# A change to a kernel

A Trainium2 kernel in raw Bass. Each change is traced through the code before it is run; then its result is given, and at the end why.

## The inputs

From the reference program:

~~~python
D_MODEL = 1024
BATCH = 1
SEQ = 256
DEPTH = 1
CHUNK = 64
N_META = 16
Q_BLOCK = 128
HEAD_DIM = 64
N_HEADS_FOX = 8
N_HEADS_SB = 8
WIDTH_FOX = N_HEADS_FOX * HEAD_DIM
WIDTH_SB = N_HEADS_SB * HEAD_DIM
D_FF = 2816
CONV_WIDTH = 3
EPS = 1e-6
SPLIT_SIZES = (WIDTH_FOX, WIDTH_FOX, WIDTH_FOX, N_HEADS_FOX,
               WIDTH_SB, WIDTH_SB, WIDTH_SB, D_MODEL, D_MODEL)
PROJ_WIDTH = sum(SPLIT_SIZES)
SPLIT_POINTS = tuple(sum(SPLIT_SIZES[:i + 1]) for i in range(len(SPLIT_SIZES) - 1))
PLE_DIM = 256
N_DIFF_HEADS = 8
DIFF_HEAD_DIM = 64
DIFF_V_DIM = 2 * DIFF_HEAD_DIM
N_RET_HEADS = 4
RET_KEY_DIM = 128
RET_VAL_DIM = 2 * RET_KEY_DIM
D_FF_2 = 4 * D_MODEL
RET_CHUNK = 128
DIFF_QK_W = N_DIFF_HEADS * 2 * DIFF_HEAD_DIM
DIFF_V_W = N_DIFF_HEADS * DIFF_V_DIM
RET_QK_W = N_RET_HEADS * RET_KEY_DIM
RET_V_W = N_RET_HEADS * RET_VAL_DIM
D_IN = sum(IN_SPLITS)
_drawn_inputs = setup_inputs
def setup_inputs(seed=0):
    out = dict(first_inputs(seed))
    for name, value in second_inputs(seed + 1).items():
        if name != "x":
            out[name + "_2"] = value
    return out
def setup_inputs(seed=0):
    import zlib
    import numpy as np
    out = dict(_drawn_inputs(seed))
    spreads = {}
    factors = {'conv_b': 3.039,
     'g_mix_2': 5.298,
     'lam_q1_2': 200.0,
     'lam_k1_2': 5.993,
     'lam_q2_2': 40.84,
     'lam_k2_2': 23.877,
     'g_diff_sub_2': 190.3,
     'g_ret_sub_2': 37.996,
     'g_mlp_2': 13.837,
     'g_ple_2': 200.0,
     'w_ple_gate_2': 31.568,
     'p_2': 8.0,
     'w_ple_2': 8.0}
    for name, (base, spread) in spreads.items():
        noise = np.random.default_rng([zlib.crc32(name.encode()), seed]).standard_normal(out[name].shape)
        drawn = base * np.exp(spread * noise) if base else spread * noise
        out[name] = __import__('jax').numpy.asarray(drawn.astype(out[name].dtype))
    for name, factor in factors.items():
        out[name] = (out[name] * factor).astype(out[name].dtype)
    return out
~~~

## The kernel

This version passes the check below. Parts that the changes do not touch are left out, as marked.

~~~python
from contextlib import ExitStack
import numpy as np
import concourse.bass as bass
from concourse import mybir
P = 128
F32 = mybir.dt.float32
F32R = mybir.dt.float32r
ALU = mybir.AluOpType
ACT = mybir.ActivationFunctionType
AX = mybir.AxisListType
EXP_SET = "natural_log_exp_and_others"
SIG_SET = "sigmoid_and_others"
GELU_SET = "gelu_apprx_tanh_and_others"
NM = 16
L = 272
T0 = 14
LQ = L - T0
S = 256
KT = 8
# ... lines 20 to 23 left out
BIG = 2.0 ** 108
# ... lines 25 to 59 left out
DIFF_AT = [6, 10, 14, 18, 24, 28, 34, 38]
DIFF_AV = [7, 7, 9, 9, 9, 9, 9, 9]
RET_AT = [64, 64, 66, 66]
SILU_AT = [81 + 3 * m for m in range(8)]
C_IDENT, C_NEGU = 0, 128
# ... lines 65 to 71 left out
COL_BF, COL_GDIFF, COL_GRET, COL_EPS = 56, 57, 58, 66
# ... lines 73 to 78 left out
def program(nc, wts, xT, cst, fcst, lamv, pT, out):
    ctx = ExitStack()
    with ctx:
        def sb(name, shape, dt=F32):
            return ctx.enter_context(nc.sbuf_tensor(name, shape, dt))
        def sem(name):
            return ctx.enter_context(nc.semaphore(name))
        raw = sb("raw", [P, NRAW, 1024])
        wh = sb("wh", [P, NHL, 1024], F32R)
        wl = sb("wl", [P, NHL, 1024], F32R)
        xc = sb("xc", [P, KT + KT * L])
        g0 = xc[:, 0:KT]
        hT = xc[:, KT:KT + KT * L].rearrange("p (k t) -> p k t", k=KT)
        xnh = sb("xnh", [P, KT, L], F32R)
        xnl = sb("xnl", [P, KT, L], F32R)
        a1h = sb("a1h", [P, KT, LQ], F32R)
        a1l = sb("a1l", [P, KT, LQ], F32R)
        a2h = sb("a2h", [P, KT, S], F32R)
        a2l = sb("a2l", [P, KT, S], F32R)
        qk = sb("qk", [P, 16, L])
        va = sb("va", [P, 12, 512])
        gt = sb("gt", [P, 16, LQ])
        gr = sb("gr", [P, KT, S])
        work = sb("work", [P, 8, 418])
        tmpb = sb("tmpb", [P, 6, L])
        rb = sb("rb", [P, 2, L])
        small = sb("small", [P, 64])
        smallh = sb("smallh", [P, 2, 64])
# ... lines 107 to 112 stand in the diff
        fcol = ccol[:, COL_F:COL_F + 8 * KT].rearrange("p (k c) -> p k c", k=KT)
        negr = sb("negr", [P, 128], F32R)
        neg1r = sb("neg1r", [P, 128], F32R)
        SB_AH = lambda h: a1h[:, 0:4, :].rearrange("p a b -> p (a b)")[:, 418 * (h % 2):418 * (h % 2) + 418]
        SB_AL = lambda h: a1l[:, 0:4, :].rearrange("p a b -> p (a b)")[:, 418 * (h % 2):418 * (h % 2) + 418]
        lamb = gr[:, 0, :].rearrange("p (a b) -> p a b", a=4)
        kb = gr[:, 1:7, :].rearrange("p a b -> p (a b)").rearrange("p (m t) -> p m t", m=4)
        bank = [ctx.enter_context(nc.psum_tensor(f"bank{i}", [P, 512], F32)) for i in range(8)]
        ident = csb[:, C_IDENT:C_IDENT + 128]
        ones = onesb[:, :]
# ... lines 123 to 127 left out
        eps = ccol[:, COL_EPS:COL_EPS + 1]
        b8 = ccol[0:8, COL_BF:COL_BF + 1]
        nc_sb = tmpb[0:8, 5, :]
        s_raw = [sem(f"s_raw{i}") for i in range(NRAW)]
        s_x = [sem("s_x0"), sem("s_x1")]
        s_h0, s_h1, s_l0, s_l1 = sem("s_h0"), sem("s_h1"), sem("s_l0"), sem("s_l1")
        s_col, s_cst, s_lam, s_p, s_out = sem("s_col"), sem("s_cst"), sem("s_lam"), sem("s_p"), sem("s_out")
        s_init, s_pad = sem("s_init"), sem("s_pad")
        s_hi, s_hid, s_lo, s_blk = sem("s_hi"), sem("s_hid"), sem("s_lo"), sem("s_blk")
        s_sqa, s_sqd, s_sq, s_sqp = sem("s_sqa"), sem("s_sqd"), sem("s_sq"), sem("s_sqp")
        s_sum, s_ln, s_rs = sem("s_sum"), sem("s_ln"), sem("s_rs")
        s_xhi, s_xlo = sem("s_xhi"), sem("s_xlo")
        s_meta, s_vm = sem("s_meta"), sem("s_vm")
        s_rtc0 = sem("s_rtc0")
        s_va, s_evA, s_evD = sem("s_va"), sem("s_evA"), sem("s_evD")
        s_fgh, s_fgl, s_fgp, s_fgs = sem("s_fgh"), sem("s_fgl"), sem("s_fgp"), sem("s_fgs")
        s_fa, s_fd, s_selr = sem("s_fa"), sem("s_fd"), sem("s_selr")
        s_mb, s_mtr, s_md, s_me = sem("s_mb"), sem("s_mtr"), sem("s_md"), sem("s_me")
        s_z, s_ab, s_ex, s_lg, s_sp, s_mk = (sem(f"s_{n}") for n in ("z", "ab", "ex", "lg", "sp", "mk"))
        s_cum, s_e, s_emk, s_av, s_ohi, s_olo = (sem(f"s_{n}") for n in ("cum", "e", "emk", "av", "ohi", "olo"))
        s_fb, s_fm, s_fe, s_fn = (sem(f"s_{n}") for n in ("fb", "fm", "fe", "fn"))
        s_ft, s_fx1, s_fx0 = sem("s_ft"), sem("s_fx1"), sem("s_fx0")
        s_fz, s_fq = sem("s_fz"), sem("s_fq")
        s_gs = sem("s_gs")
        s_negr, s_ahi, s_alo = sem("s_negr"), sem("s_ahi"), sem("s_alo")
        s_m1, s_m3, s_m3d = sem("s_m1"), sem("s_m3"), sem("s_m3d")
        s_mt, s_an, s_hd = sem("s_mt"), sem("s_an"), sem("s_hd")
        s_rtc, s_u = sem("s_rtc"), sem("s_u")
        s_cv, s_ca, s_cb, s_gl, s_gv = (sem(f"s_{n}") for n in ("cv", "ca", "cb", "gl", "gv"))
# ... lines 157 to 163 stand in the diff
        s_rqa, s_pt = sem("s_rqa"), sem("s_pt")
        s_sg, s_sm, s_sh, s_yr = sem("s_sg"), sem("s_sm"), sem("s_sh"), sem("s_yr")
        s_x2, s_ph, s_pl, s_pp, s_rl, s_zq, s_x3 = (sem(f"s_{n}") for n in ("xm2", "ph", "pl", "pp", "rl", "zq", "x3"))
        s_gq, s_gg, s_gm, s_xf, s_y, s_yd, s_sqf, s_yt = (sem(f"s_{n}") for n in ("gq", "gg", "gm", "xf", "y", "yd", "sqf", "yt"))
        s_oa, s_od = sem("s_oa"), sem("s_od")
# ... lines 169 to 185 left out
        B_S2, B_T2, B_O2 = (3, 4), 5, (6, 7)
        RET_SUM = lambda h: bank[B_S2[0] if h % 2 else B_T2][:, 0:S]
        VR_BANK = ((0, 1), (2, 5))
        W_OUT_BANK = lambda m: m if m < 7 else 4
        p_in = va[:, 0, :].rearrange("p (k t) -> p k t", k=2)
# ... lines 191 to 196 stand in the diff
        r_tok0 = smallh[:, 0, 16:22]
        R_AT = ((0, 128), (128, 128), (NM, 128), (NM + 128, 128), (S, NM), (0, NM))
        GATE_BANK, B_GS = (1, 3, 4, 5, 7, 4, 5, 7), 6
        YT = lambda b, half: bank[2 * b + half]
        r_fin = small[:, 56:58]
        def tensor_engine(e):
            def mm(o, lhsT, rhs, start, stop):
                return e.matmul(o, lhsT, rhs, start=start, stop=stop, skip_group_check=True)
            def warm(n, b):
                for _ in range(n):
                    mm(bank[b][:, 0:P], ones, ones, True, True)
# ... lines 208 to 245 left out
            def values(i0, banks, starts, inst, meta=None, pump=None, m0=0, vh=xnh, vl=xnl):
                for q in range(4):
# ... lines 248 to 250 left out
                    for kk in range(2):
# ... lines 252 to 259 left out
                        for b, c0 in zip(banks, starts):
                            mm(bank[b][:, :], vh[:, k, c0:c0 + 128], mh, k == 0, False)
                            mm(bank[b][:, :], vh[:, k, c0:c0 + 128], ml, False, False)
# ... lines 263 to 265 left out
                        if meta is not None:
                            e.wait_ge(s_meta, 4 * k + 2 + (2 if m0 == 0 else 0))
                            mm(bank[meta][:, :], a1h[:, k, m0:m0 + 128], mh, k == 0, False)
                            t = mm(bank[meta][:, :], a1h[:, k, m0:m0 + 128], ml, False, k == KT - 1)
# ... lines 270 to 275 left out
            def input_sum(n):
                if n == 6:
                    e.wait_ge(s_sq, 3)
                    mm(bank[7][:, 0:L], ones, qk[:, 0, :], True, True).then_inc(s_sum, 1)
# ... lines 280 to 476 left out
            mm(bank[7][:, 0:LQ], ones, qk[:, 9 + 7 % 4, 0:LQ], False, True).then_inc(s_sum, 1)
# ... lines 478 to 483 left out
            def up_sum(k):
                if k < 4:
# ... lines 486 to 488 left out
                    mm(bank[4][:, 0:LQ], ones, qk[:, 8 + k, 0:LQ], k == 0, False)
            group(B_FF, [bank[b][:, 0:LQ] for b in range(3)], 0, LQ, N_UP1, A1H, A1L, after=up_sum)
            e.wait_ge(s_sq, 3 + 2)
            mm(bank[4][:, 0:LQ], ones, qk[:, 12, 0:LQ], False, True).then_inc(s_sum, 1)
# ... lines 493 to 520 left out
            for k in (6, 7):
                e.wait_ge(s_sqa, 20 + k + 1)
                mm(bank[0][:, 0:S], ones, qk[:, k, 0:S], k == 6, False)
            e.wait_ge(s_sq, 5 + 5)
            mm(bank[0][:, 0:S], ones, qk[:, 5, 0:S], False, True).then_inc(s_sum, 1)
# ... lines 526 to 528 left out
            def value_root(n):
                if n == 3:
                    e.wait_ge(s_pp, 4)
                    e.wait_ge(s_sq, 10 + 3)
                    mm(bank[2][:, 0:S], ones, qk[:, 8, 0:S], True, False).then_inc(s_sum, 1)
            e.wait_ge(s_an, 8 + 2)
            values(B_V2, (3, 4), (0, 128), N_IN2, vh=a2h, vl=a2l)
            e.wait_ge(s_an, 16)
            values(B_V2 + 4, (6, 7), (0, 128), N_IN2, vh=a2h, vl=a2l, pump=value_root)
# ... lines 538 to 551 left out
            def diff_turn(h):
# ... lines 553 to 557 left out
                e.transpose(tb_[:, 0:128], ee[:, 0:128], ident)
                e.transpose(tb_[:, 128:256], ee[:, 128:256], ident)
                e.transpose(tb_[:, 256:384], ee[:, 256:384], ident).then_inc(s_dt, 1)
            def diff_av(h):
                par = h % 2
                o, at = bank[B_O2[par]], work[:, 4 * par + 3, 0:384]
                vh = lambda c: va[:, 2 * (h // 4) + c, (h % 4) * 128:(h % 4) * 128 + 128]
                e.wait_ge(s_dc, h + 1)
# ... lines 566 to 578 stand in the diff
                if h < 2:
                    e.wait_ge(s_dm, 5 * 7 + 4)
                else:
                    e.wait_ge(s_rp, h - 1)
                mm(s[:, 0:256], KR(h)[:, 0:128], QR(h), True, False)
                mm(s[:, 256:384], KR(h)[:, 128:256], QR(h)[:, 128:256], False, True).then_inc(s_rz, 1)
            def ret_av(h):
                par = h % 2
                o, p = bank[B_O2[par]], work[:, 4 * par, 0:384]
# ... lines 588 to 594 stand in the diff
                    v = lambda c, j=j: va[:, 4 + 2 * (h // 2) + c, (h % 2) * 256 + j * 128:(h % 2) * 256 + (j + 1) * 128]
                    mm(o[:, j * S:j * S + S], v(0), p[:, 0:256], j == 0, False)
                    t = mm(o[:, j * S + 128:j * S + S], v(1), p[:, 256:384], False, j == 1)
                t.then_inc(s_ro, 1)
            def ret_sum(h):
# ... lines 600 to 604 left out
                mm(RET_SUM(h), ones, qk[:, 8 + 2 * h, 0:S], True, True).then_inc(s_rss, 1)
            def pump2(p):
                for h in range(8):
                    j = p - DIFF_AT[h]
                    if j == 0:
                        diff_scores(h)
                    elif j == 5:
# ... lines 612 to 619 stand in the diff
                        ret_scores(h)
                    elif j == 2:
                        ret_av(h)
                    elif j == 5:
                        ret_sum(h)
# ... lines 625 to 633 left out
            for r in range(2):
# ... lines 635 to 639 left out
                values(B_VR + 4 * r, VR_BANK[r], (0, 128), N_IN2,
                       vh=a2h, vl=a2l, pump=lambda n: pump2(48 + 8 * r + n))
            for t in range(28, 52):
                proj2(t, B_GR + t - 28, 64 + 2 * (t - 28))
            A1 = (lambda k: a1h[:, k, 0:S]), (lambda k: a1l[:, k, 0:S])
            for m in range(8):
                for r, (ah, al) in enumerate((A1, (XH(0, S), XL(0, S)))):
                    b = (2 * m + r) % 8
                    if m == 0 and r == 0:
                        e.wait_ge(s_ya, 8)
# ... lines 650 to 663 left out
            for m in range(3, 8):
# ... lines 665 to 669 left out
                if m == 7:
                    e.wait_ge(s_sqp, Q_UP2 + 5)
                    mm(bank[7][:, 0:S], ones, qk[:, 2, 0:S], True, False)
                    e.wait_ge(s_sqa, 36 + 7)
                    mm(bank[7][:, 0:S], ones, qk[:, 3 + 6 % 4, 0:S], False, False)
            def up2_sum(k):
                if k == 3:
                    e.wait_ge(s_sqa, 36 + 8)
                    mm(bank[7][:, 0:S], ones, qk[:, 3 + 7 % 4, 0:S], False, True).then_inc(s_sum, 1)
# ... lines 679 to 691 left out
            def gate_sum():
                e.wait_ge(s_x3, 6)
                e.wait_ge(s_sq, 13 + 3)
                mm(bank[B_GS][:, 0:S], ones, qk[:, 0, 0:S], True, True).then_inc(s_sum, 1)
# ... lines 696 to 733 left out
        def scalar_engine(e):
            made = {"n": 0}
            def hi_to(n):
                for i in range(made["n"], min(n, N_BLOCKS)):
                    if not by_vector(i):
# ... lines 739 to 741 left out
                        e.activation(wh[:, i % NHL, :], raw[:, i % NRAW, :], ACT.Copy).then_inc(s_hi, 1)
                made["n"] = max(made["n"], n)
            def root(n, b, cols, width):
                r = rb[:, n % 2, 0:cols]
                e.wait_ge(s_sum, n + 1)
                e.activation(r, b, ACT.Ln, bias=eps, scale=1.0 / width).then_inc(s_ln, 1)
                e.wait_ge(s_ln, n + 1)
                e.activation(r, r, ACT.Exp, scale=-0.5).then_inc(s_rs, 1)
            e.preload_act_table_set(EXP_SET)
            def input_hi(k):
                e.wait_ge(s_x[X_PART[k]], 16)
                e.activation(xnh[:, k, :], hT[:, k, :], ACT.Identity, scale=g0[:, k:k + 1]).then_inc(s_xhi, 1)
            e.wait_ge(s_raw[0], 16)
            e.activation(wh[:, 0, 512:1024], raw[:, 0, 512:1024], ACT.Copy).then_inc(s_hi, 1)
# ... lines 756 to 758 left out
            for k in range(2, KT):
                input_hi(k)
                if k % 2:
                    hi_to((k + 1) // 2)
                    for i in (0, 2) if k == 3 else (k - 1,):
                        e.activation(qk[:, i, :], hT[:, i, :], ACT.Square).then_inc(s_sqa, 1)
# ... lines 765 to 770 left out
            e.activation(selr[:, :], csb[0:104, C_SEL:C_SEL + 8], ACT.Copy).then_inc(s_selr, 1)
            e.activation(negr[:, :], negu, ACT.Copy).then_inc(s_negr, 1)
            e.wait_ge(s_pad, 5)
            e.activation(fg[:, :, 0:8], fcol, ACT.Copy).then_inc(s_fgh, 1)
            def forget():
                w0 = work[0:8, 3, 0:L]
                e.wait_ge(s_fd, 1)
                e.activation(w0, work[0:8, 7, 0:L], ACT.Abs, bias=b8).then_inc(s_fa, 1)
                e.wait_ge(s_fa, 1)
                e.activation(w0, w0, ACT.Exp, scale=-1.0).then_inc(s_fa, 1)
# ... lines 781 to 813 left out
            def fox_exp(h):
# ... lines 815 to 818 left out
                for c, (a, b) in enumerate(CK):
                    e.activation(px[:, a:b], px[:, a:b], ACT.Exp, bias=nb[:, c:c + 1],
                                 accum_out=sm[:, c:c + 1]).then_inc(s_fe, 1)
# ... lines 822 to 866 left out
            def mix_hi(inst, m, dst):
# ... lines 868 to 871 left out
                e.activation(dst[:, m, :], tmpb[:, 2 * m % 6, 0:dst.shape[-1]], ACT.Copy).then_inc(s_xhi, 1)
            for m in range(8):
                hi_to(B_WO + m + 4)
                if m == 6:
                    e.wait_ge(s_p, 16)
                    for k in range(2):
                        e.activation(ph(k), p_in[:, k, :], ACT.Copy).then_inc(s_ph, 1)
# ... lines 879 to 884 left out
            for m in range(8):
# ... lines 886 to 890 left out
                e.activation(qk[:, 8 if m == 0 else 9 + m % 4, 0:LQ], bank[MIX_BANK[m]][:, 0:LQ], ACT.Square).then_inc(s_sqa, 1)
            root(1, bank[7][:, 0:LQ], LQ, 1024)
            def weighed_hi(k, dst, src, gcol):
                e.activation(dst, src, ACT.Identity, scale=ccol[:, gcol + k:gcol + k + 1]).then_inc(s_xhi, 1)
            def ple_out(q):
# ... lines 896 to 899 left out
                e.activation(gt[:, 2 * q:2 * q + 2, 0:S], bank[PLE_BANK[q]][:, 0:512].rearrange("p (j n) -> p j n", j=2),
                             ACT.Copy).then_inc(s_pp, 1)
            def residual_hi(n, n0, n1, gcol, dst):
                for k in range(KT):
# ... lines 904 to 909 left out
                    e.activation(qk[:, 8 + k, 0:n1 - n0], hT[:, k, n0:n1], ACT.Square).then_inc(s_sqa, 1)
            residual_hi(0, T0, L, COL_G2, a1h)
# ... lines 912 to 916 left out
            def z_hi(n, zi, src, done, freed):
# ... lines 918 to 920 left out
                e.activation(a2h[:, zi, :], src, ACT.Copy).then_inc(s_zh, 1)
            for j in range(FF1 + LAG1):
                if j < FF1:
                    for half in range(2):
# ... lines 925 to 932 left out
                        e.activation(tmpb[:, slot, 0:S], work[:, (2 * j + half) % 8, 2:2 + S], ACT.Identity,
                                     bias=ccol[:, c + 3:c + 4], scale=ccol[:, c + 2:c + 3]).then_inc(s_cv, 1)
                        if (j, half) == (0, 0):
                            e.preload_act_table_set(GELU_SET)
                        if half == 0 and j:
                            z_hi(j, (j - 1) % 4, tmpb[:, (2 * j - 1) % 6, 0:S], s_gv, down1(j - 5) if j >= 5 else None)
# ... lines 939 to 941 left out
                    g = tmpb[:, 2 * j % 6, 0:S]
# ... lines 943 to 947 left out
                elif j == FF1:
                    z_hi(j, (j - 1) % 4, tmpb[:, (2 * j - 1) % 6, 0:S], s_gv, down1(j - 5))
                if LAG1 <= j <= FF1 and j != FF1 - 1:
                    hi_to(down1(j - LAG1) + 4)
            for k in range(KT):
# ... lines 953 to 956 left out
                e.activation(qk[:, k, 0:S], FD(k), ACT.Square).then_inc(s_sqa, 1)
# ... lines 958 to 967 left out
            for j in range(2):
                e.wait_ge(s_lmd, j + 1)
                e.activation(small[:, 51 + j:52 + j], small[:, 49 + j:50 + j], ACT.Exp).then_inc(s_lma, 1)
            def diff_slope(h):
# ... lines 972 to 974 left out
                e.activation(work[:, 4 * (h % 2) + 2, 0:384], dist, ACT.Copy, scale=2.0 ** (-(h + 1))).then_inc(s_db, 1)
            def diff_exp(h):
# ... lines 977 to 979 left out
                for c in range(2):
                    ee = work[:, 4 * par + c, 0:384]
                    for j, (a, b) in enumerate(DK):
                        e.activation(ee[:, a:b], ee[:, a:b], ACT.Exp, bias=nb[:, 2 * c + j:2 * c + j + 1],
                                     accum_out=sm[:, 2 * c + j:2 * c + j + 1]).then_inc(s_de, 1)
            def diff_copy(h):
                e.wait_ge(s_dt, h + 1)
                if h >= 2:
                    e.wait_ge(s_do, h - 1)
# ... lines 989 to 1008 stand in the diff
                    e.activation(qk[:, 8 + 2 * h + j, 0:S], qk[:, 2 * h + j, 0:S], ACT.Square).then_inc(s_rq, 1)
            def ret_root(h):
                r = r_ret(h)
                e.wait_ge(s_rss, h + 1)
                if h >= 2:
                    e.wait_ge(s_rn, 2 * h - 2)
                e.activation(r, RET_SUM(h), ACT.Ln, bias=eps, scale=1.0 / 256).then_inc(s_rln, 1)
                e.wait_ge(s_rln, h + 1)
                e.activation(r, r, ACT.Exp, scale=-0.5).then_inc(s_rrs, 1)
            def silu_sigmoid(m):
# ... lines 1019 to 1021 left out
                e.activation(tmpb[:, m % 6, 0:S], gr[:, m, :], ACT.Sigmoid).then_inc(s_sg, 1)
            def silu_hi(m):
                e.wait_ge(s_sm, 2 * m + 2)
                e.activation(xnh[:, m, 0:S], tmpb[:, m % 6, 0:S], ACT.Copy).then_inc(s_sh, 1)
            def pump2(p):
                for h in range(8):
                    j = p - DIFF_AT[h]
                    a = j - DIFF_AV[h]
                    if j == 0:
                        diff_slope(h)
                    elif j == 2:
                        diff_exp(h)
                    elif j == 5 and h < 7:
# ... lines 1035 to 1043 stand in the diff
                for h in range(4):
                    j = p - RET_AT[h]
                    if j == 2:
                        ret_square(h)
                    elif j == 5:
                        ret_root(h)
                if p == 79:
# ... lines 1051 to 1086 left out
            for m in range(8):
# ... lines 1088 to 1090 left out
                weighed_hi(m, a1h[:, m, 0:S], xk(m), COL_GMLP)
                if m >= 5:
                    e.wait_ge(s_sqp, Q_UP2 + m - 4)
                e.activation(qk[:, 2 if m == 0 else 3 + m % 4, 0:S], xk(m), ACT.Square).then_inc(s_sqa, 1)
# ... lines 1095 to 1097 left out
            for j in range(FF2 + LAG2):
                if j < FF2:
                    if j > 1:
                        hi_to(up2(j) + 4)
                    x = tmpb[:, j % 6, 0:S]
                    e.wait_ge(s_rl, j + 1)
                    e.activation(x, x, ACT.Square).then_inc(s_zq, 1)
                if 0 < j <= FF2:
                    z_hi(FF1 + j, (j - 1) % 4, tmpb[:, (j - 1) % 6, 0:S], s_zq, down2(j - 5) if j >= 5 else None)
                if j >= LAG2:
                    hi_to(down2(j - LAG2) + 4)
            for m in range(8):
                e.wait_ge(s_x3, m + 1)
                weighed_hi(m, a1h[:, m, 0:S], xk(m), COL_GPLE)
                e.activation(qk[:, m, 0:S], xk(m), ACT.Square).then_inc(s_sqa, 1)
# ... lines 1113 to 1115 left out
            def gate_square(m):
# ... lines 1117 to 1119 left out
                e.activation(qk[:, 0 if m == 0 else 1 + m % 4, 0:S], xk(m), ACT.Square).then_inc(s_sqa, 1)
                e.activation(gr[:, m, :], xk(m), ACT.Identity, scale=ccol[:, COL_GFIN + m:COL_GFIN + m + 1]).then_inc(s_y, 1)
# ... lines 1122 to 1131 left out
            e.activation(r_fin, bank[B_GS][:, 0:2], ACT.Ln, bias=eps, scale=1.0 / 1024).then_inc(s_ln, 1)
            e.wait_ge(s_ln, 8)
            e.activation(r_fin, r_fin, ACT.Exp, scale=-0.5).then_inc(s_rs, 1)
            e.wait_ge(s_rs, 8)
            e.wait_ge(s_yt, 4)
            for b in range(2):
                e.activation(va[:, 2 * b, :], YT(b, 0)[:, :], ACT.Identity, scale=r_fin[:, b:b + 1]).then_inc(s_oa, 1)
        def vector_engine(e):
            made = {"n": 0}
            def lo_to(n):
                for i in range(made["n"], min(n, N_BLOCKS)):
# ... lines 1143 to 1151 left out
                    e.tensor_tensor(lo, src, hi.bitcast(F32), ALU.subtract).then_inc(s_lo, 1)
                made["n"] = max(made["n"], n)
            def low(lo, src, hi):
                return e.tensor_tensor(lo, src, hi.bitcast(F32), ALU.subtract)
            def weighed_lo(inst, k, lo, hi, src, gcol, cols=ccol):
                e.wait_ge(s_xhi, 8 * inst + k + 1)
                e.scalar_tensor_tensor(lo, src, cols[:, gcol + k:gcol + k + 1], hi.bitcast(F32), ALU.mult,
                                       ALU.subtract).then_inc(s_xlo, 1)
            e.memset(ones, 1.0).then_inc(s_init, 1)
            e.memset(a1h[:, :, 0:128].bitcast(F32), 0.0).then_inc(s_init, 1)
            def square_tree(k, n, cols, done):
                while n > 1:
                    n //= 2
                    e.tensor_tensor(qk[:, k:k + n, 0:cols], qk[:, k:k + n, 0:cols], qk[:, k + n:k + 2 * n, 0:cols],
                                    ALU.add).then_inc(s_sq, 1)
# ... lines 1167 to 1173 left out
            def half_lo(i, c, made_hi, done):
                e.wait_ge(made_hi, 1)
                e.tensor_tensor(wl[:, i, c:c + 512], raw[:, i, c:c + 512], wh[:, i, c:c + 512].bitcast(F32),
                                ALU.subtract).then_inc(done, 1)
# ... lines 1178 to 1199 left out
            def values_out(i0, n, dst, meta, banks, r, r_meta):
# ... lines 1201 to 1205 left out
                e.tensor_tensor(d, d, o[0:NM, :], ALU.add).then_inc(s_va, 1)
# ... lines 1207 to 1364 left out
            def mix(inst, m, n, oa, ob, ga, gb):
# ... lines 1366 to 1371 left out
                if m == 7:
                    e.wait_ge(s_m1, base + 16)
                    e.tensor_tensor(x1, x1, x2, ALU.add).then_inc(s_m3d, 1)
            def mix_lo(inst, m, hi, lo):
                e.wait_ge(s_xhi, 8 * inst + m + 1)
                low(lo[:, m, :], tmpb[:, 2 * m % 6, 0:lo.shape[-1]], hi[:, m, :]).then_inc(s_xlo, 1)
            for m in range(8):
                lo_to(B_WO + m + 4)
                if m == 7:
                    for k in range(2):
                        e.wait_ge(s_ph, k + 1)
                        low(pl(k), p_in[:, k, :], ph(k)).then_inc(s_pl, 1)
# ... lines 1384 to 1398 left out
            def add_normed(n, src, gcol, r, root, n0, n1, inst, gnext, hi, lo, between):
# ... lines 1400 to 1407 left out
                for k in range(KT + 1):
                    if k < KT - 1:
                        weigh(k + 1)
                    if k < KT:
                        e.wait_ge(s_an, 8 * n + k + 1)
                        e.scalar_tensor_tensor(h(k), x(k), 1.0, h(k), ALU.mult, ALU.add).then_inc(s_hd, 1)
# ... lines 1414 to 1421 left out
            def z_lo(n, zi, src):
                e.wait_ge(s_zh, n)
                low(a2l[:, zi, :], src, a2h[:, zi, :]).then_inc(s_zl, 1)
# ... lines 1425 to 1434 left out
            for j in range(FF1 + LAG1):
                if j < FF1:
                    for half in range(2):
# ... lines 1438 to 1443 left out
                        e.scalar_tensor_tensor(x, u[:, 1:1 + S], ccol[:, c + 1:c + 2], x, ALU.mult, ALU.add).then_inc(s_ca, 1)
# ... lines 1445 to 1447 left out
                        e.scalar_tensor_tensor(x, u[:, 0:S], ccol[:, c:c + 1], x, ALU.mult, ALU.add).then_inc(s_cb, 1)
# ... lines 1449 to 1456 left out
                elif j == FF1:
                    z_lo(j, (j - 1) % 4, tmpb[:, (2 * j - 1) % 6, 0:S])
# ... lines 1459 to 1462 left out
            for k in range(1, 6, 2):
                e.wait_ge(s_sqa, 20 + k + 1)
                e.tensor_tensor(qk[:, k, 0:S], qk[:, k, 0:S], qk[:, k - 1, 0:S], ALU.add).then_inc(s_sq, 1)
                if k > 1:
                    e.wait_ge(s_sq, 5 + k - 1)
                    e.tensor_tensor(qk[:, k, 0:S], qk[:, k, 0:S], qk[:, k - 2, 0:S], ALU.add).then_inc(s_sq, 1)
# ... lines 1469 to 1483 left out
            for b in range(2):
                e.tensor_tensor_reduce(tmpb[:, b, 0:128], rb[:, 0, b * 128:b * 128 + 128], ident, 1.0, 0.0, ALU.mult, ALU.add,
# ... lines 1486 to 1490 left out
            lam, gdiff = small[:, 48:49], small[:, 53:54]
            e.wait_ge(s_lam, 16)
            for j in range(2):
                e.tensor_tensor_reduce(lamb[:, 2 * j, :], lamb[:, 2 * j, :], lamb[:, 2 * j + 1, :], 1.0, 0.0, ALU.mult, ALU.add,
                                       small[:, 49 + j:50 + j]).then_inc(s_lmd, 1)
            e.wait_ge(s_lma, 2)
            e.tensor_tensor(lam, small[:, 51:52], small[:, 52:53], ALU.subtract).then_inc(s_lmd, 1)
            e.wait_ge(s_lmd, 3)
            e.tensor_scalar(lam, lam, 0.8 - 0.6, None, ALU.add).then_inc(s_lmd, 1)
            e.tensor_scalar(gdiff, ccol[:, COL_GDIFF:COL_GDIFF + 1], 1.0 - (0.8 - 0.6), None, ALU.mult).then_inc(s_lmd, 1)
            def diff_max(h):
                par = h % 2
                bias = work[:, 4 * par + 2, 0:384]
# ... lines 1504 to 1508 left out
                for c in range(2):
                    e.wait_ge(s_ds, 2 * h + c + 1)
                    for j, (a, b) in enumerate(DK):
                        e.tensor_tensor_reduce(work[:, 4 * par + c, a:b], bank[B_S2[c]][:, a:b], bias[:, a:b], 1.0, NEG,
                                               ALU.add, ALU.max, mx[:, 2 * c + j:2 * c + j + 1]).then_inc(s_dm, 1)
                e.wait_ge(s_dm, 5 * h + 4)
                e.tensor_scalar(nb, mx, -1.0, None, ALU.mult).then_inc(s_dm, 1)
            def diff_combine(h):
# ... lines 1517 to 1522 left out
                e.wait_ge(s_lmd, 4)
                e.tensor_scalar(sm[:, 2:4], sm[:, 2:4], lam, None, ALU.mult).then_inc(s_dn, 1)
                for j, (a, b) in enumerate(DK):
                    if j == 0:
                        e.wait_ge(s_dn, 6 * h + 2)
                    e.tensor_scalar(e1[:, a:b], e1[:, a:b], sm[:, 2 + j:3 + j], None, ALU.mult).then_inc(s_dn, 1)
                    e.wait_ge(s_dn, 6 * h + 3 + 2 * j)
                    e.scalar_tensor_tensor(e0[:, a:b], e0[:, a:b], sm[:, j:j + 1], e1[:, a:b], ALU.mult,
                                           ALU.subtract).then_inc(s_dn, 1)
            def diff_clamp(h):
# ... lines 1533 to 1555 stand in the diff
                e.wait_ge(s_cst, 16)
                if h >= 2:
                    e.wait_ge(s_ro, h - 1)
                else:
                    e.wait_ge(s_dt, 8)
                e.tensor_tensor(work[:, 4 * par, 0:384], bank[B_S2[par]][:, 0:384], decay[:, h, :], ALU.mult).then_inc(s_rp, 1)
            def ret_copy(h):
                e.wait_ge(s_ro, h + 1)
                e.wait_ge(s_ya, 2 * h + 2)
                e.tensor_copy(qk[:, 2 * h:2 * h + 2, 0:S],
                              bank[B_O2[h % 2]][:, 0:512].rearrange("p (j n) -> p j n", j=2)).then_inc(s_ry, 1)
            def ret_add(h):
                a = qk[:, 8 + 2 * h, 0:S]
                e.wait_ge(s_rq, 2 * h + 2)
                e.tensor_tensor(a, a, qk[:, 9 + 2 * h, 0:S], ALU.add).then_inc(s_rqa, 1)
# ... lines 1571 to 1577 left out
            def silu_mult(m):
                x = tmpb[:, m % 6, 0:S]
# ... lines 1580 to 1584 left out
            def silu_lo(m):
                e.wait_ge(s_sh, m + 1)
                low(xnl[:, m, 0:S], tmpb[:, m % 6, 0:S], xnh[:, m, 0:S]).then_inc(s_yr, 1)
            def pump2(p):
                for h in range(8):
                    j = p - DIFF_AT[h]
                    a = j - DIFF_AV[h]
                    if j == 1:
                        diff_max(h)
                    elif j == 3:
# ... lines 1595 to 1603 stand in the diff
                for h in range(4):
                    j = p - RET_AT[h]
                    if j == 0:
                        ret_decay(h)
                    elif j == 2:
                        ret_copy(h)
                    elif j == 3:
# ... lines 1611 to 1657 left out
            def mix_out(m):
                e.wait_ge(s_blk, B_WOUT2 + m + 1)
                e.tensor_tensor(xk(m), xk(m), bank[W_OUT_BANK(m)][:, 0:S], ALU.add).then_inc(s_x2, 1)
# ... lines 1661 to 1664 left out
            for m in range(8):
# ... lines 1666 to 1669 left out
                weighed_lo(N_UP2, m, a1l[:, m, 0:S], a1h[:, m, 0:S], xk(m), COL_GMLP)
            lo_to(B_FF2 + 5)
            for j in range(FF2 + LAG2):
                if j < FF2 and j > 1:
                    lo_to(up2(j) + 4)
                if j < FF2:
# ... lines 1676 to 1680 left out
                    e.scalar_tensor_tensor(tmpb[:, j % 6, 0:S], bank[j % 4][:, 0:S], 0.0, rb[:, 1, 0:S], ALU.max,
# ... lines 1682 to 1686 left out
            def block_out(m):
# ... lines 1688 to 1691 left out
                e.tensor_tensor(xk(m), xk(m), FD(m), ALU.add).then_inc(s_x3, 1)
# ... lines 1693 to 1702 left out
            def gate_root(m):
# ... lines 1704 to 1708 left out
                e.tensor_tensor(tmpb[:, m % 6, 0:S], bank[GATE_BANK[m]][:, 0:S], rb[:, 0, 0:S], ALU.mult).then_inc(s_gq, 1)
            def gate_add(m):
# ... lines 1711 to 1714 left out
                e.tensor_tensor(xk(m), xk(m), x, ALU.add).then_inc(s_xf, 1)
# ... lines 1716 to 1729 left out
        def gpsimd_engine(e):
            e.memset(a1h[:, :, 128:256].bitcast(F32), 0.0).then_inc(s_pad, 1)
# ... lines 1732 to 1739 left out
            for k in range(KT):
                e.wait_ge(s_xhi, k + 1)
                e.tensor_copy(a1h[:, k, 128:128 + NM], xnh[:, k, S:L]).then_inc(s_meta, 1)
                e.wait_ge(s_xlo, k + 1)
                e.tensor_copy(a1h[:, k, 192:192 + NM], xnl[:, k, S:L]).then_inc(s_meta, 1)
                e.tensor_copy(a1h[:, k, 0:NM], xnh[:, k, 0:NM]).then_inc(s_meta, 1)
                e.tensor_copy(a1h[:, k, 64:64 + NM], xnl[:, k, 0:NM]).then_inc(s_meta, 1)
# ... lines 1747 to 1765 left out
            def fox_meta(h):
# ... lines 1767 to 1771 left out
                e.tensor_copy(work[0:NM, 4 * par + 3, 0:2], small[0:NM, 16 + 2 * h:18 + 2 * h]).then_inc(s_fq, 1)
# ... lines 1773 to 1776 left out
            def mix_add(base, n):
                for m in range(7):
                    x1, x2 = tmpb[:, 2 * m % 6, 0:n], tmpb[:, (2 * m + 1) % 6, 0:n]
                    e.wait_ge(s_m1, base + 2 * m + 2)
                    e.tensor_tensor(x1, x1, x2, ALU.add).then_inc(s_m3, 1)
            def square_add(q0, acc, buf, n, cols, sq0):
                for m in range(1, n + 1):
                    e.wait_ge(s_sqa, sq0 + m + 1)
                    if m > 1:
                        e.wait_ge(s_sqp, q0 + m - 1)
                    e.tensor_tensor(qk[:, acc, 0:cols], qk[:, acc, 0:cols], qk[:, buf(m), 0:cols], ALU.add).then_inc(s_sqp, 1)
            mix_add(0, LQ)
# ... lines 1789 to 1798 stand in the diff
        def sync_engine(e):
            def load(i):
                if i >= NRAW:
                    e.wait_ge(s_lo, i - NRAW + 1)
                e.dma_start(raw[:, i % NRAW, :], wts[i]).then_inc(s_raw[i % NRAW], 16)
# ... lines 1804 to 1850 left out
def kernel(**inputs):
# ... lines 1852 to 1862 left out
    at = np.cumsum([0, 512, 512, 512, 8, 512, 512, 512, 1024, 1024])
    qa, ka, v_a, fa, qb, kb, v_b, ga, gb = (w_in[:, s:e] for s, e in zip(at[:-1], at[1:]))
# ... lines 1865 to 1874 left out
    at = np.cumsum([0, 1024, 1024, 1024, 512, 512, 1024, 1024, 1024, 1024])
    q2, k2, v2, qr, kr, vr, g_r, g_a2, g_r2 = (w2[:, s:e] for s, e in zip(at[:-1], at[1:]))
# ... lines 1877 to 1920 left out
~~~

## The check

Each version is built for the chip and then run in the instruction-level simulator with its race detector on. The run must end, and the outputs must be finite and agree with the reference within bounds. A version can fail by a data race, a semaphore race, a deadlock, NaN or inf, wrong values, a read of memory that it has not written, or a refusal by the build. The simulator fills memory that was never written with NaN and refuses most reads of bytes that still belong to an earlier tile.

## Change 1, to the kernel above

~~~diff
--- before.py
+++ after.py
@@ -107,6 +107,7 @@
         ccol = sb("ccol", [P, NCOL])
         csb = sb("csb", [P, NCST])
         onesb = sb("onesb", [P, 128])
+        dsm = sb("dsm", [P, 8, 6])
         cfh = a2h[0:104, :, :].rearrange("p a b -> p (a b)")[:, 0:L]
         selr = sb("selr", [104, 8], F32R)
         fg = a2l[:, 0:4, :].rearrange("p a (b c) -> p (a b) c", b=2)
@@ -157,7 +158,7 @@
         s_zh, s_zl, s_down = sem("s_zh"), sem("s_zl"), sem("s_down")
         s_lmd, s_lma = sem("s_lmd"), sem("s_lma")
         s_ds, s_db, s_dm, s_de, s_dn, s_dt, s_dc = (sem(f"s_{n}") for n in ("ds", "db", "dm", "de", "dn", "dt", "dc"))
-        s_do, s_dx, s_dsq, s_dss, s_dv, s_dl = (sem(f"s_{n}") for n in ("do", "dx", "dsq", "dss", "dv", "dl"))
+        s_do, s_dx, s_dsq, s_dbk, s_dv, s_dl = (sem(f"s_{n}") for n in ("do", "dx", "dsq", "dbk", "dv", "dl"))
         s_dp, s_dr, s_dw, s_dh, s_ya = (sem(f"s_{n}") for n in ("dp", "dr", "dw", "dh", "ya"))
         s_rz, s_rp, s_ro, s_ry, s_rq, s_rss, s_rln, s_rrs, s_rn = (
             sem(f"s_{n}") for n in ("rz", "rp", "ro", "ry", "rq", "rss", "rln", "rrs", "rn"))
@@ -191,6 +192,9 @@
         ph = lambda k: a2h[:, 4 + k, :]
         pl = lambda k: a2l[:, 4 + k, :]
         PLE_BANK = (5, 6, 1, 2)
+        d_ss = lambda h: dsm[:, h, 0:2]
+        d_v1 = lambda h: dsm[:, h, 2:4]
+        d_v2 = lambda h: dsm[:, h, 4:6]
         r_ret = lambda h: work[:, 4 * (h % 2) + 1, 0:S]
         MIX_BANK = (0, 1, 2, 3, 4, 5, 6, 4)
         r_tok = small[:, 58:60]
@@ -566,13 +570,18 @@
                 if h < 2:
                     e.wait_ge(s_va, 12)
                 else:
-                    e.wait_ge(s_dr, 2 * (h - 2) + 1)
-                mm(o[:, 0:S], vh(0), at[:, 0:256], True, False)
-                mm(o[:, 128:S], vh(1), at[:, 256:384], False, True).then_inc(s_do, 1)
-            def diff_sum(h):
+                    e.wait_ge(s_dx, h - 1)
+                mm(o[:, 0:128], at[:, 0:128], vh(0), True, True)
+                mm(o[:, 128:S], at[:, 128:256], vh(0), True, False)
+                mm(o[:, 128:S], at[:, 256:384], vh(1), False, True).then_inc(s_do, 1)
+            def diff_back(h):
                 o = bank[B_O2[h % 2]]
-                e.wait_ge(s_dsq, h + 1)
-                mm(o[:, S:2 * S], ones, qk[:, 8 + h, 0:S], False, True).then_inc(s_dss, 1)
+                e.wait_ge(s_dr, 3 * h + 3)
+                if h >= 2:
+                    e.wait_ge(s_dh, h - 1)
+                    e.wait_ge(s_ya, h - 1)
+                e.transpose(o[:, S:S + 128], qk[:, h, 0:128], ident)
+                e.transpose(o[:, S + 128:2 * S], qk[:, h, 128:S], ident).then_inc(s_dbk, 1)
             def ret_scores(h):
                 s = bank[B_S2[h % 2]]
                 e.wait_ge(*ev2(23))
@@ -588,7 +597,7 @@
                 e.wait_ge(s_rp, h + 1)
                 if h < 2:
                     e.wait_ge(*ev2(27))
-                    e.wait_ge(s_dr, 2 * (6 + par) + 1)
+                    e.wait_ge(s_ya, 7 + par)
                 else:
                     e.wait_ge(s_ry, h - 1)
                 for j in range(2):
@@ -612,8 +621,8 @@
                         diff_turn(h)
                     elif j == DIFF_AV[h]:
                         diff_av(h)
-                    elif j == DIFF_AV[h] + 4:
-                        diff_sum(h)
+                    elif j == DIFF_AV[h] + 8:
+                        diff_back(h)
                 for h in range(4):
                     j = p - RET_AT[h]
                     if j == 0:
@@ -989,20 +998,22 @@
                 e.activation(work[:, 4 * (h % 2) + 3, 0:384], bank[B_T2][:, 0:384], ACT.Copy).then_inc(s_dc, 1)
             def diff_square(h):
                 e.wait_ge(s_dx, h + 1)
-                e.activation(qk[:, 8 + h, 0:S], qk[:, h, 0:S], ACT.Square, scale=2.0 ** -10).then_inc(s_dsq, 1)
+                for b in range(2):
+                    c = slice(b * 128, b * 128 + 128)
+                    e.activation(qk[:, 8 + h, c], qk[:, h, c], ACT.Square, scale=2.0 ** -10,
+                                 accum_out=d_ss(h)[:, b:b + 1]).then_inc(s_dsq, 1)
             def diff_logs(h):
-                v1, v2 = tmpb[:, h % 6, 0:S], qk[:, 8 + h, 0:S]
                 e.wait_ge(s_dv, 2 * h + 1)
-                e.activation(v1, v1, ACT.Ln, bias=eps, scale=2.0 ** 13).then_inc(s_dl, 1)
+                e.activation(d_v1(h), d_v1(h), ACT.Ln, bias=eps, scale=2.0 ** 13).then_inc(s_dl, 1)
                 e.wait_ge(s_dv, 2 * h + 2)
-                e.activation(v2, v2, ACT.Ln, scale=2.0 ** -50).then_inc(s_dl, 1)
+                e.activation(d_v2(h), d_v2(h), ACT.Ln, scale=2.0 ** -50).then_inc(s_dl, 1)
             def diff_root(h):
-                v2 = qk[:, 8 + h, 0:S]
                 e.wait_ge(s_dp, h + 1)
-                e.activation(v2, v2, ACT.Exp, scale=-0.5).then_inc(s_dw, 1)
+                e.activation(d_v2(h), d_v2(h), ACT.Exp, scale=-0.5).then_inc(s_dw, 1)
             def diff_hi(h):
-                e.wait_ge(s_dr, 2 * h + 2)
-                e.activation(a1h[:, h, 0:S], qk[:, h, 0:S], ACT.Copy).then_inc(s_dh, 1)
+                e.wait_ge(s_dbk, h + 1)
+                e.wait_ge(s_lmd, 5)
+                e.activation(a1h[:, h, 0:S], bank[B_O2[h % 2]][:, S:2 * S], ACT.Identity, scale=small[:, 53:54]).then_inc(s_dh, 1)
             def ret_square(h):
                 e.wait_ge(s_ry, h + 1)
                 for j in range(2):
@@ -1035,9 +1046,9 @@
                         diff_copy(h)
                     elif a == (0 if h == 6 else 2):
                         diff_square(h)
-                    elif a == 6:
+                    elif a == 4:
                         diff_logs(h)
-                    elif a == 7:
+                    elif a == 5:
                         diff_root(h)
                     elif a == 9:
                         diff_hi(h)
@@ -1533,23 +1544,20 @@
                 e.wait_ge(s_do, h + 1)
                 e.tensor_scalar(qk[:, h, 0:S], bank[B_O2[h % 2]][:, 0:S], 2.0 ** 64, -2.0 ** 64, ALU.min, ALU.max).then_inc(s_dx, 1)
             def diff_parts(h):
-                ss = bank[B_O2[h % 2]][:, S:2 * S]
-                e.wait_ge(s_dss, h + 1)
-                if h >= 6:
-                    e.wait_ge(s_dp, h - 5)
-                e.tensor_scalar(tmpb[:, h % 6, 0:S], ss, 2.0 ** 50, None, ALU.min).then_inc(s_dv, 1)
-                e.tensor_scalar(qk[:, 8 + h, 0:S], ss, 2.0 ** 50, BIG, ALU.max, ALU.min).then_inc(s_dv, 1)
+                e.wait_ge(s_dsq, 2 * h + 2)
+                e.tensor_scalar(d_v1(h), d_ss(h), 2.0 ** 50, None, ALU.min).then_inc(s_dv, 1)
+                e.tensor_scalar(d_v2(h), d_ss(h), 2.0 ** 50, BIG, ALU.max, ALU.min).then_inc(s_dv, 1)
             def diff_scale(h):
-                x, v2 = qk[:, h, 0:S], qk[:, 8 + h, 0:S]
-                ss = bank[B_O2[h % 2]][:, S:2 * S]
                 e.wait_ge(s_dw, h + 1)
-                e.scalar_tensor_tensor(v2, ss, BIG, v2, ALU.is_lt, ALU.mult).then_inc(s_dr, 1)
-                e.wait_ge(s_dr, 2 * h + 1)
-                e.wait_ge(s_lmd, 5)
-                e.scalar_tensor_tensor(x, x, gdiff, v2, ALU.mult, ALU.mult).then_inc(s_dr, 1)
+                e.scalar_tensor_tensor(d_v2(h), d_ss(h), BIG, d_v2(h), ALU.is_lt, ALU.mult).then_inc(s_dr, 1)
+                e.wait_ge(s_dr, 3 * h + 1)
+                for b in range(2):
+                    x = qk[:, h, b * 128:b * 128 + 128]
+                    e.tensor_scalar(x, x, d_v2(h)[:, b:b + 1], None, ALU.mult).then_inc(s_dr, 1)
             def diff_lo(h):
                 e.wait_ge(s_dh, h + 1)
-                low(a1l[:, h, 0:S], qk[:, h, 0:S], a1h[:, h, 0:S]).then_inc(s_ya, 1)
+                e.scalar_tensor_tensor(a1l[:, h, 0:S], bank[B_O2[h % 2]][:, S:2 * S], gdiff, a1h[:, h, 0:S].bitcast(F32),
+                                       ALU.mult, ALU.subtract).then_inc(s_ya, 1)
             def ret_decay(h):
                 par = h % 2
                 e.wait_ge(s_rz, h + 1)
@@ -1595,9 +1603,9 @@
                         diff_combine(h)
                     elif a == (0 if h == 6 else 1):
                         diff_clamp(h)
-                    elif a == 5:
+                    elif a == 3:
                         diff_parts(h)
-                    elif a == 8:
+                    elif a == 6:
                         diff_scale(h)
                     elif a == 10:
                         diff_lo(h)
@@ -1789,10 +1797,9 @@
             square_add(Q_MIX1, 8, lambda m: 9 + m % 4, 5, LQ, 4)
             for p in range(112):
                 for h in range(8):
-                    if p == DIFF_AT[h] + DIFF_AV[h] + 6:
-                        v2 = qk[:, 8 + h, 0:S]
+                    if p == DIFF_AT[h] + DIFF_AV[h] + 4:
                         e.wait_ge(s_dl, 2 * h + 2)
-                        e.tensor_tensor(v2, tmpb[:, h % 6, 0:S], v2, ALU.add).then_inc(s_dp, 1)
+                        e.tensor_tensor(d_v2(h), d_v1(h), d_v2(h), ALU.add).then_inc(s_dp, 1)
             mix_add(16, S)
             square_add(Q_UP2, 2, lambda m: 3 + m % 4, 5, S, 36)
             square_add(Q_FIN, 0, lambda m: 1 + m % 4, 3, S, 52)
~~~

### Trace

1. Inventory in diff order.
   - A new SBUF tensor `dsm` [128, 8, 6] is added, 192 bytes per partition.
   - `s_dss` goes and `s_dbk` comes. `d_ss`, `d_v1` and `d_v2` are two-column views of `dsm`, one set per head.
   - `diff_av` swaps operands, so queries land on partitions in `bank[B_O2[par]]` columns 0:256. Its wait for h >= 2 moves from `s_dr` to `s_dx`.
   - `diff_sum` becomes `diff_back`, two transposes into columns 256:512 of the same bank.
   - `ret_av` waits on `s_ya` 7+par.
   - The PE pump runs `diff_back` at AV+8.
   - Scalar: `diff_square` has two halves with `accum_out`, the logs and root work on two columns, and `diff_hi` reads PSUM.
   - Vector: parts and scale use `dsm`, `s_dr` rises three per head, and `diff_lo` reads PSUM.
   - The pump offsets move (logs 4, root 5, parts 3, scale 6), and the GpSimd add moves to +4.

2. Are the swapped products the same sum? A matmul gives `lhsT.T @ rhs`. `at[:, 0:128]` is [keys, queries] and `vh(0)` is [keys, dims], so the output is [queries 0:128, dims]. The second block adds `at[:, 128:256]` with `vh(0)` and `at[:, 256:384]` with `vh(1)`, which covers both key blocks of the causal pair. All operands are F32 as before, and each output is 128 columns. The values agree.

3. Do the start flags damage the sum? By the Trainium skill's PSUM page, a first matmul clears `has_written` bits over the bank, not data. The first block is finished in one matmul. The second start sets the bits of columns 128:256 and the third matmul adds there. The transposed data in 256:512 survives as bytes. Arithmetic here is sound.

4. Normalisation chain for head 0.
   - Clamp raises `s_dx` to 1, and the two squares raise `s_dsq` to 2, each writing one column of `d_ss`.
   - Parts waits `2 * h + 2` = 2 and raises `s_dv` to 2. The logs wait 1 and 2 and raise `s_dl` to 2.
   - GpSimd waits 2 and raises `s_dp` to 1; root gives `s_dw` 1.
   - Scale's first op raises `s_dr` to 1, the wait for `3 * h + 1` = 1 passes, and the two multiplies bring 3. `diff_back` waits `3 * h + 3` = 3.
   - Head 7: `s_dsq` 16, `s_dr` 22 then 24. These match.
   Each column of `dsm` is written before its reader, by these waits. Each head owns its six columns, so there is no reuse across heads.

5. Is the formula preserved? The old `ones` product summed squares over dims on partitions. Now dims lie on the free axis and `accum_out` sums them. After the clamp at 2^64 and scale 2^-10, a square is at most 2^108 and 128 of them 2^115, which is finite. The scalar is per query, which is now a partition, so `d_v2(h)[:, b:b + 1]` is the right factor. `gdiff` is per dim and is applied after the transpose, where dims are partitions again. It is written before use: `diff_hi` waits `s_lmd` 5, and `diff_lo` waits `s_dh`, which follows that wait.

6. Operands. The transposes read `qk` in SBUF with F32 `ident` and write F32 PSUM, 128 columns each. `diff_lo` has one PSUM tensor, one SBUF tensor and a pointer scalar, so only one input is from PSUM. GpSimd touches only `dsm`. All are legal. The SBUF growth is 192 bytes and the total cannot be formed, since NRAW and other sizes are left out.

7. Can the pumps deadlock? The av points are 13, 17, 23, 27, 33, 37, 43, 47. For head 0: clamp 14, square 15, parts 16, logs and GpSimd add 17, root 18, scale 19, back 21, hi 22, lo 23. Head 2: back 31 waits `s_dh` 1 and `s_ya` 1, produced at 22 and 23. Head 6, with clamp and square both at 43: Vector raises `s_dx` before Scalar needs it. Head 7: back 55, hi 56, lo 57, before `ret_av(0)` at 66. No cycle shows in the printed lines.

8. Reuse of `qk`. `ret_copy(0)` waits `s_ya` 2, so `diff_back(0)` and `diff_back(1)` have read rows 0 and 1, via `s_dbk`, `s_dh`, `s_ya`. `ret_av(0)` waits `s_ya` 7 and `ret_av(1)` waits 8, past the last reads of banks 6 and 7 respectively (heads 6 and 7). Those two places are covered.

9. Who still uses an O bank when `diff_av(h)` writes it? For h = 2 the bank is `B_O2[0]` = 6. The printed waits are `e.wait_ge(s_dc, h + 1)` = 3 and `e.wait_ge(s_dx, h - 1)` = 1. The second says that clamp 0 has read columns 0:256. But `diff_back(0)` at PE point 21 filled columns 256:512 of bank 6. `diff_hi(0)` reads these on Scalar at 22 and `diff_lo(0)` on Vector at 23. `diff_av(2)` is PE point 23. Does `s_dc` 3 imply them? `diff_copy(2)` is Scalar's point 14+5 = 19, which precedes `diff_hi(0)` in that queue. It implies nothing about point 22. `s_dx` 1 is Vector point 14, also earlier.

10. Could another PE wait between the transposes and `diff_av(2)` supply the order? At point 23 the head loop takes head 2 before head 3, so `diff_turn(3)` comes after. At 22 no diff call falls due on PE. Projection waits are partly left out. Point 18's `diff_scores(3)` precedes `diff_back(0)`. No printed line carries `s_dh` 1 or `s_ya` 1 to PE before `diff_av(2)`; the waits in `diff_back(2)` at 31 come after it.

11. Does the column split help? The bytes are disjoint, 0:256 against 256:512. The Trainium skill's PSUM page says that TensorE writing and ScalarE or VectorE reading one bank and quadrant at once raises a collision even at disjoint columns, and that guarding must be by bank. All 128 partitions are used by both sides. The removed wait, `s_dr` at `2 * (h - 2) + 1`, covered the last PSUM read of the older version, `ss` in `diff_scale`. The new last readers are `diff_hi` and `diff_lo`, and the new wait covers neither.

12. The pattern recurs: av 3 at 27 against hi 1 at 26 and lo 1 at 27 (bank 7); av 4 at 33 against hi 2 at 32 and lo 2 at 33; av 5 at 37 against hi 3 at 36 and lo 3 at 37; av 6 at 43 against hi 4 at 42 and lo 4 at 43; av 7 at 47 against hi 5 at 46 and lo 5 at 47. In the other direction, `diff_back(h)` falls after clamp h through `s_dr` and before av h+2 in the PE queue, so it does not meet a clamp read. Scalar `diff_hi(0)` and Vector `diff_clamp(2)` are ordered because `diff_lo(0)` waits `s_dh` first.

13. Weighing. Values, counts and progress all hold. The one fault is the O bank: PE's products for head h+2 are not ordered after Scalar's and Vector's reads of head h's transposed half. The bytes do not overlap, yet it stands as a bank conflict. Some doubt remains over the left-out projection waits. The forecast is a race report on bank 6, first at `diff_av(2)` against `diff_hi(0)` or `diff_lo(0)`.

Verdict before the run: it fails with a data race (chance of passing: 27 in 100).

### Result

The version failed with a data race.

~~~text
PsumBankConflict: PSUM bank conflict (core 0): Activation READ(bank6) and the earlier PE WRITE(bank6) both use PSUM bank 6, partitions 0-31, and nothing orders them: the earlier instruction is PE instruction #3587 and engine Activation is only synchronized with PE instructions through #3560.
Prior Instruction I-9296 :  PE Matmult out=[dt.float32@bank6_set+128:[[512, 128], [1, 128]]] in=[dt.float32@va_set+768:[[6144, 128], [1, 128]], dt.float32@work_set+1510:[[3344, 128], [1, 128]]] start_tensor_calc=False stop_tensor_calc=True tile_size=(128, 128) tile_position=(0, 0)  update:S[s_do]++1
Current Instruction I-1659 : ACT Activation wait:S[s_lmd]>=5 out=[dt.float32r@a1h_set:[[2064, 128], [1, 256]]] in=[dt.float32@bank6_set+256:[[512, 128], [1, 256]], 0, dt.float32@small_set+53:[[64, 128], [1, 1]], 0] func=ActivationFunctionType.Identity  update:S[s_dh]++1
~~~

## Trying a fix

Step 9 found it: `va_set+768` and `work_set+1510` identify `diff_av(2)` (PE #3587), `a1h_set` offset 0 identifies `diff_hi(0)`, and Activation knows PE through #3560. PE must wait for `s_ya`. Heads 0 to 5 move two points earlier, preserving the old two-point lead.

~~~diff
--- before.py
+++ after.py
@@ -571,5 +571,5 @@
                     e.wait_ge(s_va, 12)
                 else:
-                    e.wait_ge(s_dx, h - 1)
+                    e.wait_ge(s_ya, h - 1)
                 mm(o[:, 0:128], at[:, 0:128], vh(0), True, True)
                 mm(o[:, 128:S], at[:, 128:256], vh(0), True, False)
@@ -622,5 +622,5 @@
                     elif j == DIFF_AV[h]:
                         diff_av(h)
-                    elif j == DIFF_AV[h] + 8:
+                    elif j == DIFF_AV[h] + (6 if h < 6 else 8):
                         diff_back(h)
                 for h in range(4):
@@ -1045,11 +1045,11 @@
                     elif j == 5 and h < 7:
                         diff_copy(h)
-                    elif a == (0 if h == 6 else 2):
+                    elif a == (0 if h <= 6 else 2):
                         diff_square(h)
-                    elif a == 4:
+                    elif a == (2 if h < 6 else 4):
                         diff_logs(h)
-                    elif a == 5:
+                    elif a == (3 if h < 6 else 5):
                         diff_root(h)
-                    elif a == 9:
+                    elif a == (7 if h < 6 else 9):
                         diff_hi(h)
                 for h in range(4):
@@ -1602,11 +1602,11 @@
                     elif j == 3:
                         diff_combine(h)
-                    elif a == (0 if h == 6 else 1):
+                    elif a == (0 if h <= 6 else 1):
                         diff_clamp(h)
-                    elif a == 3:
+                    elif a == (1 if h < 6 else 3):
                         diff_parts(h)
-                    elif a == 6:
+                    elif a == (4 if h < 6 else 6):
                         diff_scale(h)
-                    elif a == 10:
+                    elif a == (8 if h < 6 else 10):
                         diff_lo(h)
                 for h in range(4):
@@ -1798,5 +1798,5 @@
             for p in range(112):
                 for h in range(8):
-                    if p == DIFF_AT[h] + DIFF_AV[h] + 4:
+                    if p == DIFF_AT[h] + DIFF_AV[h] + (2 if h < 6 else 4):
                         e.wait_ge(s_dl, 2 * h + 2)
                         e.tensor_tensor(d_v2(h), d_v1(h), d_v2(h), ALU.add).then_inc(s_dp, 1)
~~~

`s_ya` at h-1 follows `diff_lo(h-2)`, which itself waits for `diff_hi(h-2)`, so both PSUM reads precede `diff_av(h)`. Every low part for heads 0 to 5 now stands two points before the product that needs it, and no count changes. The risk is a deadlock through left-out projection waits, now that clamp and square share the product's point, or another race that the first report hid. Head 6 already used that placement, so passing is more likely. Chance of passing: 77 in 100.

The patched version passed the check.

The run confirms that the wait and the earlier points together remove the conflict without deadlock; it was not run on a chip. This cures the fault, and gives up overlap of `diff_av(h)` with head h-2's last PSUM reads. No run tested the wait alone, so the need for the shifts is unproven. Not all moved two points: for heads 0 to 5 `diff_clamp` moved one. The `s_dh` and `s_ya` waits in `diff_back` are now redundant.

## Why change 1 failed

The deciding rule is the Trainium skill's PSUM page: two engines must be kept apart by bank and quadrant, even at disjoint columns. Before the change, `e.wait_ge(s_dr, 2 * (h - 2) + 1)` covered the last PSUM read, `ss` in `diff_scale`. By that page a chip that overlaps the accesses raises `PSUM_COLLISION` and can return wrong reads.

The trace in hindsight. The forecast before the first run was right. Step 9 decided it, and step 11 supplied the bank rule. Step 10 rested partly on left-out projection waits; the message settles that doubt for the pair that it reports. The pair with `diff_lo(0)` and the recurrences in step 12 were not run to a report of their own, and the patched version's `s_ya` wait covers them all.

To carry over. When a change adds later readers of another half of a PSUM bank, check that the next access by another engine to any column of that bank, in a quadrant that they read, is ordered after each of those readers, since disjoint columns do not separate engines.
